# A change to a kernel

A Trainium2 kernel in Tile. Each change is traced through the code before it is run; then its result is given, and at the end why.

## The inputs

From the reference program:

~~~python
D_MODEL = 1024
BATCH = 1
SEQ = 512
DEPTH = 2
GRID_W = 64
CTX_LEN = 256
N_MIXERS = 4
EPS = 1e-6
ROPE_THETA = 10000.0
Q_BLOCK = 128
NEG_INF = -1e30
MLA_HEADS = 16
MLA_NOPE = 64
MLA_ROPE = 32
MLA_QK = MLA_NOPE + MLA_ROPE
MLA_V = 64
MLA_Q_LORA = 384
MLA_KV_LORA = 256
S5_GROUP = 16
S5_GROUPS = D_MODEL // S5_GROUP
S5_STATE = 64
S5_DT_MIN = 1e-3
S5_DT_MAX = 1e-1
NA_HEADS = 16
NA_HEAD_DIM = D_MODEL // NA_HEADS
NA_WIN_H = 8
NA_WIN_W = 16
GQA_HEADS = 8
GQA_KV_HEADS = 2
GQA_HEAD_DIM = D_MODEL // GQA_HEADS
FFN_HIDDEN = -(-(8 * D_MODEL) // (3 * 256)) * 256
kernel_name = 'hybrid_interleaved_mla_s5_natten_gqa_dit'
~~~

The reference program's inputs, by name, type and shape:

~~~text
x: float32 [1, 512, 1024]
c: float32 [1, 1024]
ctx: float32 [1, 256, 1024]
c_ctx: float32 [1024]
ada_w: float32 [2, 1024, 6144]
ada_b: float32 [2, 6144]
norm_mix: float32 [2, 1024]
norm_ffn: float32 [2, 1024]
ffn_w_in: float32 [2, 1024, 5632]
ffn_w_out: float32 [2, 2816, 1024]
mla_w_in: float32 [1, 1024, 672]
mla_g_q: float32 [1, 384]
mla_g_kv: float32 [1, 256]
mla_w_uq: float32 [1, 384, 1536]
mla_w_ukv: float32 [1, 256, 2048]
mla_g_qn: float32 [1, 96]
mla_g_kn: float32 [1, 96]
mla_w_o: float32 [1, 1024, 1024]
s5_a_re: float32 [1, 2, 64, 64]
s5_a_im: float32 [1, 2, 64, 64]
s5_log_dt: float32 [1, 2, 64]
s5_b_re: float32 [1, 2, 64, 64, 16]
s5_b_im: float32 [1, 2, 64, 64, 16]
s5_c_re: float32 [1, 2, 64, 16, 64]
s5_c_im: float32 [1, 2, 64, 16, 64]
s5_d: float32 [1, 1024]
s5_w_glu: float32 [1, 1024, 2048]
na_w_qkv: float32 [0, 1024, 3072]
na_g_qn: float32 [0, 64]
na_g_kn: float32 [0, 64]
na_rpb: float32 [0, 16, 15, 31]
na_w_o: float32 [0, 1024, 1024]
gqa_w_qkv: float32 [0, 1024, 1536]
gqa_g_qn: float32 [0, 128]
gqa_g_kn: float32 [0, 128]
gqa_w_o: float32 [0, 1024, 1024]
~~~

## The kernel

This version passes the check below. Parts that the changes do not touch are left out, as marked.

~~~python
import math
from contextlib import ExitStack
import numpy as np
import concourse.bass as bass
import concourse.tile as tile
from concourse import mybir
from concourse._compat import with_exitstack
F32 = mybir.dt.float32
F32R = mybir.dt.float32r
AF = mybir.ActivationFunctionType
ALU = mybir.AluOpType
AX = mybir.AxisListType
PSUM = bass.MemoryType.PSUM
P = 128
D = 1024
KT = D // P
NL = 512
NC = 256
T = NL + NC
NT = T // P
# ... lines 21 to 30 stand in the diff
NOPE = 64
ROPE = 32
QK = NOPE + ROPE
DV = 64
QL = 384
KVL = 256
HT = 22
HBLK = [(0, 8), (8, 15), (15, 22)]
CONSTS = [("cc", 2 * KT), ("ident", P), ("gnorm", 4 * KT), ("ada_b", 96), ("gqk", 2), ("grope", 4 * ROPE),
          ("s5_d", KT), ("i16", 16)]
@with_exitstack
def trunk_kernel(ctx: ExitStack, tc: tile.TileContext, ins: dict, outs: dict):
    nc = tc.nc
    const = ctx.enter_context(tc.tile_pool(name="const", bufs=1, reuse_waits="tile"))
    wst = ctx.enter_context(tc.tile_pool(name="wst", bufs=1, reuse_waits="tile"))
    def pool(name, **kw):
        return tc.tile_pool(name=name, bufs=1, reuse_waits="tile", **kw)
    banks = ExitStack()
    cur = {}
    def use_banks(name, two, one):
        banks.close()
        cur["pool"] = banks.enter_context(tc.tile_pool(name=name, bufs=1, space=PSUM, reuse_waits="tile"))
        cur["n"] = (two, one)
    def ps2(name):
        return cur["pool"].tile([P, 1024], F32, tag="s2", name=name, bufs=cur["n"][0])
    def ps1(name):
        return cur["pool"].tile([P, 512], F32, tag="s1", name=name, bufs=cur["n"][1])
    use_banks("psum_z", 3, 2)
    def split_by(eng, hi, lo, src, pin=False):
        ins_ = nc.scalar.activation(hi, src, AF.Copy)
        if pin:
            tc.keep_in_program_order(ins_)
        eng.tensor_tensor(lo, src, hi.bitcast(F32), ALU.subtract)
    def split(hi, lo, src, pin=False):
        split_by(nc.vector, hi, lo, src, pin)
    more = {"pool": None}
    def load(src, cols, name, extra=False):
        pool_, tag = (more["pool"], "x") if extra and more["pool"] else (wst, "w")
        raw = pool_.tile([P, cols], F32, tag=f"{tag}_raw", name=f"wr_{name}", bufs=2)
        nc.sync.dma_start(raw, src)
        return raw, cols, name, pool_, tag
    def halve(w):
        raw, cols, name, pool_, tag = w
        hi = pool_.tile([P, cols], F32R, tag=f"{tag}_hi", name=f"wh_{name}", bufs=2)
        lo = pool_.tile([P, cols], F32R, tag=f"{tag}_lo", name=f"wl_{name}", bufs=2)
        split(hi, lo, raw, stream.pinned)
        return hi, lo
    def weight(src, cols, name):
        return halve(load(src, cols, name))
    class Stream:
        def __init__(self, specs):
            self.specs = iter(specs)
            self.loaded, self.split = [], []
            self.held = self.pinned = False
        def ahead(self, depth):
            while len(self.loaded) < depth and not self.held:
                spec = next(self.specs, None)
                if spec is None:
                    self.held = True
                    break
                self.loaded.append(load(*spec))
        def take(self):
            depth = 4 if more["pool"] else 2
            while len(self.split) < depth:
                self.ahead(depth)
                if not self.loaded:
                    break
                self.split.append(halve(self.loaded.pop(0)))
            self.ahead(depth)
            return self.split.pop(0)
# ... lines 101 to 104 left out
    for name_, n_ in CONSTS:
        views[name_] = packed[:, at : at + n_]
        at += n_
# ... lines 108 to 138 left out
    def ada_finish(layer, q, m4, acc=None):
# ... lines 140 to 147 left out
        to, b = (two(m[:, 0:16]), two(b[:, 0:16])) if mixed else (pairs(z[:, 4 * q : 4 * q + 4]) for z in (m, b))
        nc.vector.tensor_tensor(to, got, b.to_broadcast([P, 2, 2, 2]), op=ALU.add)
        if mixed or q in (2, 3) or layer == 0 and q in (8, 9):
            w_, a = (0, 8) if q < 4 else (1, 32)
            k = slice(2 * q, 2 * q + 2) if mixed else slice(4 * q - a, 4 * q - a + 4)
# ... lines 153 to 156 left out
    def ada_m4(layer, q, pool_=None):
        return (pool_ or pm).tile([P, P], F32, tag="ada_m", name=f"adam_{layer}_{q}", bufs=2)
    def ada_step(layer, q, r, w, m4):
        acc = ps1(f"ada_{layer}_{q}_{r}")
        ada_products(acc, w, r, True, True)
        if r == 0:
            nc.scalar.activation(m4, acc[:, 0:P], AF.Copy)
# ... lines 164 to 167 left out
    def ada_rest(pool_):
# ... lines 169 to 180 left out
        for j, (layer, q, h) in enumerate(todo):
# ... lines 182 to 187 left out
            if h == 0:
                m4 = ada_m4(layer, q, pool_)
                nc.scalar.activation(m4, acc[:, 0:P], AF.Copy)
# ... lines 191 to 197 left out
            yield
        ada_finish(*due)
        yield
    def ada_rows(pool_, f0, f1, n_):
        cb = pool_.tile([P, D], F32, tag="ada_c", name=f"ada_c{f0}")
        nc.sync.dma_start(cb, ins["cl"].broadcast_to([P, D]))
        nc.scalar.activation(cb, cb, AF.Silu)
        ws = {}
        def fetch(f):
            if f < f1:
                ws[f] = pool_.tile([P, D], F32, tag="ada_t", name=f"adat_{f}", bufs=n_)
                nc.sync.dma_start(ws[f], ins["ada_t"][f - 24])
        for f in range(f0, f0 + n_):
            fetch(f)
        yield
        for a in range(f0, f1, n_):
            for f in range(a, min(a + n_, f1)):
                w = ws.pop(f)
                tc.keep_in_program_order(nc.vector.scalar_tensor_tensor(
                    w, w, 1.0, cb, op0=ALU.mult, op1=ALU.mult, accum_out=mods[1][:, f, 0:1]))
                fetch(f + n_)
            if a + n_ < f1:
                yield
        m = mods[1][:, f0:f1, 0:1]
        nc.vector.tensor_add(m, m, ada_b[:, 1, f0:f1].unsqueeze(2))
        if f0 == 24:
            a = amods[3][:, :, 0:1]
            nc.vector.tensor_scalar_add(a, mods[1][:, 32:40, 0:1], 1.0)
            nc.vector.tensor_mul(a, a, gnorm[:, 3].unsqueeze(2))
        yield
# ... lines 228 to 250 left out
    class Norm:
# ... lines 252 to 265 left out
        def bcast(self):
# ... lines 267 to 275 left out
            bc = (ps2 if self.n > 512 else ps1)(f"bc{name}")
            dg = self.square(f"dg{name}")
            for i in range(nt):
                d = dg[:, i * P : (i + 1) * P]
                nc.vector.tensor_scalar(d, ident, r[:, i : i + 1], None, op0=ALU.mult)
                self.end = nc.tensor.matmul(bc[:, i * P : (i + 1) * P], ones, d, start=True, stop=True)
            return bc
    def modulate(part, which, shift, hh, hl, bc, tiles):
        v, a, b = part
        for k in range(KT):
            t = tiles[k % len(tiles)](f"hm{which}_{a}_{k}", b - a)
            nc.vector.tensor_mul(t, x[:, k, a:b], bc[:, : b - a])
# ... lines 288 to 311 left out
    with pool("pa") as pa:
# ... lines 313 to 320 left out
        def quad(q):
            acc = ps1(f"ada_0_{q}")
            for r in range(4):
                t = (4 * q + r) % 5
                w = (raw_tile(("w_raw", "w_hi", "w_lo")[t], f"adaw_0_{q}_{r}") if t < 3 else
                     pa.tile([P, 1024], F32, tag="ada", name=f"adaw_0_{q}_{r}", bufs=4))
# ... lines 327 to 329 left out
            nc.scalar.activation(m4, acc[:, 0:P], AF.Copy)
# ... lines 331 to 339 left out
        def x_norm(ci):
            x = xs[ci]
            bc = ps1(f"bc0_{ci}")
# ... lines 343 to 347 left out
            for i in range(2):
                for h in range(2):
                    nc.tensor.matmul(bc[:, 256 + i : 257 + i], sa[:, h, i * P : (i + 1) * P], ones[:, 0:1],
                                     start=(h == 0), stop=(h == 1))
            r = pa.tile([P, 2], F32, tag="rs", name=f"rs0_{ci}", bufs=2)
            nc.vector.tensor_scalar(r, bc[:, 256:258], 1.0 / D, EPS, op0=ALU.mult, op1=ALU.add)
            pow_mhalf(r, r)
            for i in range(2):
                dg = pa.tile([P, P], F32, tag="dg", name=f"dg0_{ci}_{i}", bufs=2)
                nc.vector.tensor_scalar(dg, ident, r[:, i : i + 1], None, op0=ALU.mult)
                nc.tensor.matmul(bc[:, i * P : (i + 1) * P], ones, dg, start=True, stop=True)
            nc.vector.tensor_mul(x, x, bc[:, 0:CH].unsqueeze(1).to_broadcast([P, KT, CH]))
# ... lines 360 to 371 left out
        def z_products(i, z, ks):
            hh, hl = halves[i // 2]
            sl = slice((i % 2) * P, (i % 2 + 1) * P)
# ... lines 375 to 408 left out
        def z_turn(i, zn):
            sl = slice(i * P, (i + 1) * P)
# ... lines 411 to 417 left out
        for i in range(NT):
# ... lines 419 to 437 left out
            if i == NT - 2:
                w0s = [weight(ins["mla_w_ukv"][0], 2 * 512, "ukv0"), weight(ins["mla_w_uq"][0][:, :768], 768, "uq0_0")]
                uq_raw = load(ins["mla_w_uq"][0][:, 768:], 384, "uq0_768")[0]
# ... lines 441 to 447 left out
    with pool("pc") as pc:
        class Group:
# ... lines 450 to 467 left out
            def keys(self, i):
# ... lines 469 to 472 left out
                sl = slice(i * P, (i + 1) * P)
# ... lines 474 to 478 left out
                nc.scalar.activation(kvs, kv.rearrange("p (h d) -> p h d", h=4), AF.Copy)
                ss = self.rstd(kvs[:, :, :NOPE], NOPE, f"k{g}_{i}", kss[:, i : i + 1], 1.0)
                hi = self.v[:, i, :, 0, :]
                nc.scalar.activation(hi, kvs[:, :, NOPE:], AF.Copy)
                nc.gpsimd.tensor_tensor(self.v[:, i, :, 1, :], kvs[:, :, NOPE:], hi.bitcast(F32), ALU.subtract)
                for j in range(2):
                    hs = slice(2 * j, 2 * j + 2)
# ... lines 486 to 491 left out
            def queries(self, i):
# ... lines 493 to 496 left out
                sl = slice(i * P, (i + 1) * P)
                q = ps1(f"q{g}_{i}")[:, :384]
                for k in range(3):
                    qwh, qwl = self.wq[k // 2]
                    ws = slice(384 * (k % 2), 384 * (k % 2) + 384)
# ... lines 502 to 504 left out
                nc.scalar.activation(qs, q.rearrange("p (h d) -> p h d", h=4), AF.Copy)
# ... lines 506 to 520 left out
                for j in range(2):
                    hs = slice(2 * j, 2 * j + 2)
# ... lines 523 to 528 left out
            def normalise(self):
                g, st = self.g, {}
                def start():
                    rec = pr.tile([P, NT, 4], F32, tag="rec", name=f"rec{g}")
                    st["r"] = pr.tile([P, NT, 8], F32, tag="rhl", name=f"rhl{g}")
                    for i in (slice(0, 4), slice(4, NT)):
                        nc.vector.reciprocal(rec[:, i], self.rsum[:, i])
                        split(st["r"][:, i, 0:4].bitcast(F32R), st["r"][:, i, 4:8], rec[:, i])
                def turn(c):
# ... lines 538 to 541 left out
                    nc.scalar.activation(st[c], rt[:8, : 2 * P], AF.Copy)
                def scale(c):
                    bc = ps1(f"rb{g}_{c}").rearrange("p (j t) -> p j t", j=2)
                    for j in range(2):
                        nc.tensor.matmul(bc[:, j], hselr[:, j, :], st[c], start=True, stop=True)
                    o = of[:, 2 * g : 2 * g + 2, 2 * c * P : 2 * (c + 1) * P]
                    nc.vector.tensor_mul(o, o, bc)
                return [start] + [lambda c=c, f=f: f(c) for c in range(3) for f in (turn, scale)]
        class Head:
# ... lines 551 to 553 left out
            def turn(self, j, halves=(0, 1)):
# ... lines 555 to 557 left out
                hi, lo = self.t[j]
                g = gqk[:, j : j + 1]
                for c in halves:
# ... lines 561 to 563 left out
                    cs = slice(384 * c, 384 * c + 384)
                    nc.scalar.activation(hi[:, cs], tp, AF.Copy, scale=g)
                    nc.vector.scalar_tensor_tensor(lo[:, cs], tp, g, hi[:, cs].bitcast(F32),
                                                   op0=ALU.mult, op1=ALU.subtract)
            def scores(self, i):
# ... lines 569 to 571 left out
                sl = slice(i * P, (i + 1) * P)
# ... lines 573 to 585 left out
            def turn_p(self, i, p):
                nkt = NT if i < 4 else 2
                n_ = i % 4
                if n_ == 0:
# ... lines 590 to 592 left out
                for c in range(0, nkt, 3):
# ... lines 594 to 598 left out
                    dh = self.ph[:, c : c + m, n_ * P : (n_ + 1) * P]
                    dl = self.pl[:, c : c + m, n_ * P : (n_ + 1) * P]
                    nc.scalar.activation(dh, pt3, AF.Copy)
                    nc.vector.tensor_sub(dl, pt3, dh.bitcast(F32))
                return (lambda ph=self.ph, pl=self.pl: self.values(i == 5, ph, pl)) if i in (3, 5) else None
            def values(self, isc, ph, pl):
# ... lines 605 to 612 left out
                nc.scalar.activation(o, oo[64:128, :], AF.Copy)
# ... lines 614 to 619 left out
        ada = ada_tasks(0, range(4, QUADS), lambda name: raw_tile("w_raw", name))
        for i, t in enumerate(proj[: NT + 3]):
            t()
            if i in EARLY:
                ada.pop(0)()
            if i == NT:
                head.turn(1)
        head.turn(0, (0,))
        bg0 = proj[NT + 3 :] + [lambda h=head: h.turn(0, (1,))]
# ... lines 629 to 638 left out
        for g in range(4):
            nxt = Group(g + 1) if g < 3 else None
            proj = nxt.tasks() if nxt else []
            for hd in range(4):
                following = Head(grp, hd + 1) if hd < 3 else (Head(nxt, 0) if nxt else None)
                turns = [lambda j=j: following.turn(j) for j in range(2)] if following else []
# ... lines 645 to 653 left out
                if len(ada) > left + 1:
                    bg.insert(1, ada.pop(0))
                if len(ada) > left:
                    bg.append(ada.pop(0))
# ... lines 658 to 670 left out
            advance(0)
        last = prev.normalise()
        for i in (0, 1, 3):
            last[i]()
        while product:
            advance(0)
    mla.close()
    use_banks("psum_b", 3, 2)
    px = ctx.enter_context(pool("px"))
    x = px.tile([P, KT, T], F32, tag="x", name="x")
    nc.scalar.dma_start(x[:, :, :NL], ins["xT"])
    nc.scalar.dma_start(x[:, :, NL:], ins["cT"])
    def residual(acc, part, m, gate):
        v, a, b = part
        nc.vector.scalar_tensor_tensor(x[:, m, a:b], acc, gate[:, m, v : v + 1], x[:, m, a:b],
                                       op0=ALU.mult, op1=ALU.add)
    def accs_for(parts, name, n=1):
        if len(parts) == 1:
            ts = [ps2(f"{name}_{j}") for j in range(0, n, 2)]
            w = parts[0][2] - parts[0][1]
            return [[ts[j // 2][:, 512 * (j % 2) : 512 * (j % 2) + w]] for j in range(n)]
        ts = [ps2(f"{name}_{j}") for j in range(n)]
        return [[t[:, 512 * i : 512 * i + b - a] for i, (_, a, b) in enumerate(parts)] for t in ts]
    def passes(accs, w, ops, i, k, first, last):
        wh, wl = (z[:, i * P : (i + 1) * P] for z in w)
        for st, lo, s, e in ((wh, 0, first, False), (wh, 1, False, False), (wl, 0, False, last)):
            for acc, xs in zip(accs, ops):
                nc.tensor.matmul(acc, st, xs[lo][:, k, :], start=s, stop=e)
    def linear(accs, w, ops, n=KT):
        for k in range(n):
            passes(accs, w, ops, k, k, k == 0, k == n - 1)
    def part_of(t, part):
        return t[:, :, part[1] : part[2]]
    BLOCKS = ([(0, 5), (5, 10), (10, 14), (14, 18), (18, 22)], [(0, 8), (8, 15), (15, 22)])
    def ffn_specs(layer):
        for bi, (b0, b1) in enumerate(BLOCKS[layer]):
            for ht in range(b0, b1):
                for j in range(2):
                    yield ins["ffn_w_in"][layer, ht, j], KT * P, f"wi{layer}_{ht}_{j}", layer * j > 0
            for m in range(KT):
                yield (ins["ffn_w_out"][layer, m, :, b0:b1, :].rearrange("p a b -> p (a b)"), (b1 - b0) * P,
                       f"wo{layer}_{bi}_{m}", layer * m % 2 > 0)
    def specs():
        for p_ in range(2):
            for m in range(KT):
                yield ins["mla_w_o"][m], KT * P, f"wmo{p_}_{m}", m % 2 == 0 and p_ + m > 0
        yield from ffn_specs(0)
        yield None
        for p_ in range(2):
            for m in range(1, KT):
                for j in range(2):
                    yield ins["s5_w_glu"][m, j], KT * P, f"wg{p_}_{m}_{j}", m * j > 0
        yield from ffn_specs(1)
    stream.specs = iter(specs())
    def ffn(layer, parts, pf, first, ops, hooks, norm=None, ahead=None):
        blocks = BLOCKS[layer]
        n = parts[-1][2]
        ub = max(b - a for a, b in blocks)
        gate = mod(layer, 5)
        for bi, (b0, b1) in enumerate(blocks):
            uh = pf.tile([P, ub, n], F32R, tag="uh", name=f"uh{layer}_{bi}")
            ul = pf.tile([P, ub, n], F32R, tag="ul", name=f"ul{layer}_{bi}")
            uops = [(part_of(uh, p_), part_of(ul, p_)) for p_ in parts]
            for ht in range(b0, b1):
                if ht == 0:
                    firsts = first()
                if ht < len(firsts):
                    ab = firsts[ht]
                else:
# ... lines 740 to 745 stand in the diff
                    nc.scalar.activation(sa[:, a:b], acc, AF.Silu)
                    nc.vector.tensor_mul(u[:, a:b], accb, sa[:, a:b])
                split(uh[:, ht - b0, :], ul[:, ht - b0, :], u)
                next(hooks, None)
            for m in range(KT):
                w = stream.take()
                acc, = accs_for(parts, f"fo{layer}_{bi}_{m}")
# ... lines 753 to 759 stand in the diff
                    if m == 3:
                        ahead()
                if layer and b1 == HT:
                    nc.sync.dma_start(outs["out"][:, m, :], x[:, m, :NL])
    def begin(ab, ws, i, ops, ks=range(KT)):
        for k in ks:
            for acc, w in zip(ab, ws):
                passes([acc[i]], w, [ops], k, k, k == 0, k == KT - 1)
    with pool("pd") as pd:
        def pair(name, part, tags):
            return [pd.tile([P, KT, part[2] - part[1]], F32R, tag=f"{t}{part[0]}", name=f"{name}{t}{part[0]}") for t in tags]
        o_ops = [pair("o", p_, ("hh", "hl")) for p_ in PARTS]
        def o_split(i, ks):
            for k in ks:
                split(o_ops[i][0][:, k], o_ops[i][1][:, k], of[:, k, PARTS[i][1] : PARTS[i][2]])
        o_split(0, range(6))
        last[2]()
        last[4]()
        o_split(0, (6, 7))
        last[5]()
        last[6]()
        o_split(1, range(KT))
        right.close()
        ops = []
        with pool("wx") as wx:
            tiles = [lambda nm, n, p_=p_: p_.tile([P, T], F32, tag="sq", name=nm, bufs=2)[:, :n] for p_ in (pd, wx)]
            more["pool"] = wx
            for p_, op in zip(PARTS, o_ops):
                norm = Norm(wx if p_[0] else pd, p_[2] - p_[1], f"1_{p_[0]}", None if p_[0] else T, "sqc" if p_[0] else "sq")
                early = {}
                if p_[0] == 0:
                    for m in range(3):
                        early[m] = accs_for([p_], f"mo{p_[0]}_{m}")[0], stream.take()
                        for k in range(6):
                            passes(*early[m], [op], k, k, k == 0, False)
                for m in range(KT):
                    if m in early:
                        acc, w = early[m]
                        for k in (6, 7):
                            passes(acc, w, [op], k, k, False, k == 7)
                    else:
                        acc, = accs_for([p_], f"mo{p_[0]}_{m}")
                        linear(acc, stream.take(), [op])
                    residual(acc[0], p_, m, mod(0, 2))
                    norm.add(m, x[:, m, p_[1] : p_[2]])
                if p_[0]:
                    f0 = accs_for(PARTS, "f0_0", 2), [stream.take() for _ in range(2)]
                    begin(*f0, 0, ops[0], range(5))
                hp = pair("h", p_, ("hh", "hl"))
                bc = norm.bcast()
                modulate(p_, 1, mod(0, 3), *hp, bc, tiles)
                ops.append(hp)
            norm1 = norm
            more["pool"] = None
        with pool("pf0") as pf:
            def first():
                ab, ws = f0
                with tc.issue_after(norm1.end.ins):
                    begin(ab, ws, 0, ops[0], range(5, KT))
                begin(ab, ws, 1, ops[1])
                return [ab]
            pp = right.enter_context(pool("pp", side="right"))
            def hooks0():
# ... lines 823 to 831 stand in the diff
                pq_ = right.enter_context(pool("ps5w", side="right"))
                mix["pool"] = pq_
                mix["params"] = s5_params(nc, pq_, sp)
# ... lines 835 to 841 stand in the diff
                    raw = load(ins["s5_w_glu"][0, j], KT * P, f"wg0_0_{j}")[0]
# ... lines 843 to 849 stand in the diff
                for a, v, c in chunk_columns(x[:, 0, :]):
                    nc.vector.tensor_scalar(hw[:, :, c], a, amods[2][:, 0, v : v + 1], None, op0=ALU.mult)
                mix["ht"] = ps2("s5ht0")
                for t in range(8):
                    nc.tensor.transpose(mix["ht"][:, t * P : (t + 1) * P], hw[:, t, :], ident)
                group = pq_.tile([P, 8], F32, tag="s0g", name="s0g")
                nc.vector.tensor_reduce(group, ident.rearrange("p (g c) -> p g c", c=16), AX.X, ALU.add)
                sg = pq_.tile([P, KT, 8, 2], F32, tag="s0s", name="s0s")
                for v in range(2):
                    nc.vector.tensor_tensor(sg[:, :, :, v], group.unsqueeze(1).to_broadcast([P, KT, 8]),
                                            mod(1, 0)[:, :, v : v + 1].to_broadcast([P, KT, 8]), ALU.mult)
                sel = pq_.tile([P, 16, 8], F32, tag="s0e", name="s0e")
                nc.vector.tensor_copy(sel, views["i16"].unsqueeze(2).to_broadcast([P, 16, 8]))
                sp_ = ps1("s0p")
                nc.tensor.matmul(sp_[:, 0 : 16 * KT], sel.rearrange("p c s -> p (c s)"),
                                 sg.rearrange("p k g v -> p (k g v)"), start=True, stop=True)
                mix["shift"] = pq_.tile([P, KT, 8, 2], F32, tag="s0t", name="s0t")
                nc.vector.tensor_copy(mix["shift"].rearrange("p k g v -> p (k g v)"), sp_[:, 0 : 16 * KT])
            def chunk_roots(norm):
                ss = ps1("ss2")
                for j, src in enumerate(norm.apart):
                    for t in range(8):
                        for q, o in enumerate((NL + 32 * t, 64 * t, 64 * t + 32, NL + 32 * t)):
                            nc.tensor.matmul(ss[32 * q : 32 * q + 32, t : t + 1], src[:, o : o + 32], ones[:, 0:1],
                                             start=(j == 0 and t == 0), stop=(j == LASTS and t == 7),
                                             tile_position=(0, 32 * q), skip_group_check=True)
                r = mix["r"] = mix["pool"].tile([P, 8], F32, tag="s0r", name="s0r")
                nc.vector.tensor_scalar(r, ss[:, 0:8], 1.0 / D, EPS, op0=ALU.mult, op1=ALU.add)
                pow_mhalf(r, r)
            sp, mix = {}, {}
            it = hooks0()
            norm = Norm(pd, T, "2")
            ffn(0, PARTS, pf, first, ops, it, norm, ahead)
        chunk_roots(norm)
    with pool("pg") as pg:
        def pair_tile(name):
            return pg.tile([P, 2, 2, NL], F32R, tag="pair", name=name, bufs=KT // 2)
        third = [pair_tile(f"s5_2_{j}").bitcast(F32).rearrange("p a b c -> p (a b c)") for j in range(3)]
        pairs = []
        class Gated:
            def __init__(self, lo, a, b):
                self.lo, self.a, self.b = lo, a, b
            def __getitem__(self, at):
                return pairs[at[1] // 2][:, self.lo, at[1] % 2, self.a : self.b]
        gated = lambda a, b: (Gated(0, a, b), Gated(1, a, b))
        with pool("ps5") as pq:
            def glu_ahead(kt):
                if kt == 3:
                    stream.held = False
                    stream.ahead(2)
                if kt == KT - 1:
                    both.extend(accs_for([(0, 0, NL)], "gl_0", 2))
                    first_unit(range(6))
            def first_unit(ks):
                for k in ks:
                    for acc, w in zip(both, mix["w0"]):
                        passes(acc, w, [gated(0, NL)], k, k, k == 0, k == KT - 1)
            both = []
            s5_mixer(tc, nc, pq, ps1, ps2, ins, x, ones, amods[2], mod(1, 0), sp, mix, ident, third, lambda kt: pairs.append(pair_tile(f"g{kt}")) or pairs[-1], glu_ahead, split)
            first_unit((6, 7))
        right.close()
        with pool("ph", side="right") as ph, ExitStack() as wx:
            more["pool"] = wx.enter_context(pool("wx1"))
            hh = ph.tile([P, KT, NL], F32R, tag="hh", name="hh_f1")
            hl = ph.tile([P, KT, NL], F32R, tag="hl", name="hl_f1")
            tiles = [lambda nm, n: ph.tile([P, n], F32, tag="hm", name=nm, bufs=4)]
            for p_ in HALVES:
                _, a, b = p_
                norm = Norm(ph, b - a, f"3_{a}")
                for m in range(KT):
# ... lines 920 to 939 left out
            with pool("pf1") as pf:
                ffn(1, [(0, 0, NL)], pf, first1, [(hh, hl)], ada_rows(pf, 40, 48, 2))
    banks.close()
def s5_prep(nc, const, pp, ps1, ins, ident, dsk, i16, sp):
# ... lines 944 to 949 left out
    V = nc.vector
    ts, tt, stt = V.tensor_scalar, V.tensor_tensor, V.scalar_tensor_tensor
# ... lines 952 to 955 left out
    def horner(out, x, cs):
        ts(out, x, cs[0], None, op0=ALU.mult)
        for c in cs[1:]:
# ... lines 959 to 979 left out
    yield
# ... lines 981 to 1005 left out
    V.memset(apr[:, 0, :], 1.0)
    V.memset(api[:, 0, :], 0.0)
# ... lines 1008 to 1022 left out
    yield
# ... lines 1024 to 1027 left out
    V.reciprocal(rd, rd)
# ... lines 1029 to 1039 left out
    tt(r8, r8, r8, ALU.mult)
    tt(r8, r8, r8, ALU.mult)
    sp["r8"] = r8
    hr, hi = new((P, 9, n), "hr"), new((P, 9, n), "hi")
    gr, gi = new((P, 12, n), "gr"), new((P, 12, n), "gi")
    ts(sin[:, 32:64], sin[:, 32:64], -1.0, None, op0=ALU.mult)
    cr, ci = cos, sin
    for j in range(3):
        tt(r, cr, cr, ALU.mult)
        tt(r2, ci, ci, ALU.mult)
        stt(q, cr, 2.0, ci, op0=ALU.mult, op1=ALU.mult)
        tt(hr[:, 1, :], r, r2, ALU.subtract)
        V.tensor_copy(hi[:, 1, :], q)
        cr, ci = hr[:, 1, :], hi[:, 1, :]
    for xr, xi in ((hr, hi), (gr, gi)):
        V.memset(xr[:, 0, :], 1.0)
        V.memset(xi[:, 0, :], 0.0)
    times(hr, hi, 2, 1, 1)
    times(hr, hi, 3, 1, 2)
    times(hr, hi, 5, 1, 4)
    V.tensor_copy(gr[:, 1, :], hr[:, 8, :])
    V.tensor_copy(gi[:, 1, :], hi[:, 8, :])
    times(gr, gi, 2, 1, 1)
    times(gr, gi, 3, 1, 2)
    times(gr, gi, 5, 1, 4)
    times(gr, gi, 9, 1, 3)
    yield
    dram = lambda name, shape: nc.dram_tensor(name, shape, F32, kind="Internal").ap()
    sp["en"] = dram("s5_en", [KT, P, 2, 2 * 4 * 96])
    sp["win"] = dram("s5_win", [KT, P, 2, 1024])
    sp["wout"] = dram("s5_wout", [KT, P, 2, 2, 512])
    sp["e"] = dram("s5_e", [KT, P, 240])
    sp["t"] = dram("s5_t", [KT, P, 1024])
    bds = []
    for j in range(2):
        bd = [pp.tile([P, 4, 32], F32, tag=f"bd{j}{c}", name=f"bd{j}{c}") for c in range(2)]
        for b in bd:
            nc.gpsimd.memset(b, 0.0)
        bds.append(bd)
    def outer(eng, a, b, shape, tiles, conj=False):
        full = [P, 4, *shape]
        ar, ai = (z.unsqueeze(3).to_broadcast(full) for z in a)
        br, bi = (z.unsqueeze(2).to_broadcast(full) for z in b)
        cnt[0] += 1
        t1, t2 = (pp.tile(full, F32, tag=f"ot{j}", name=f"ot{j}_{cnt[0]}") for j in range(2))
        orr, oi = tiles
        eng.tensor_tensor(t1, ar, br, ALU.mult)
        eng.tensor_tensor(t2, ai, bi, ALU.mult)
        eng.tensor_tensor(orr, t1, t2, ALU.add if conj else ALU.subtract)
        eng.tensor_tensor(t1, ar, bi, ALU.mult)
        eng.tensor_tensor(t2, ai, br, ALU.mult)
        eng.tensor_tensor(oi, t2, t1, ALU.subtract if conj else ALU.add)
    qp = lambda z: z.rearrange("p x q -> p q x")
    made = {}
    def load(kt, d):
        bc = made["bc", kt, d] = pp.tile([P, 4, 4, 16], F32, tag="bc", name=f"bc{kt}_{d}", bufs=4)
        nc.sync.dma_start(bc, ins["s5_bc"][kt, d])
    def elements(kt, d):
        cs = slice(32 * d + 4 * kt, 32 * d + 4 * kt + 4)
        bc = made["bc", kt, d]
        ts(bc[:, 3], bc[:, 3], -1.0, None, op0=ALU.mult)
        b3, t3 = ([new((P, 4, 16), f"{x}{c}") for c in range(2)] for x in ("bb", "bt"))
        f3 = [z[:, cs].unsqueeze(2).to_broadcast([P, 4, 16]) for z in (fr, fi)]
        tt(t3[0], bc[:, 0], f3[0], ALU.mult)
        tt(t3[1], bc[:, 1], f3[1], ALU.mult)
        tt(b3[0], t3[0], t3[1], ALU.subtract)
        tt(t3[0], bc[:, 1], f3[0], ALU.mult)
        tt(t3[1], bc[:, 0], f3[1], ALU.mult)
        tt(b3[1], t3[0], t3[1], ALU.add)
# ... lines 1109 to 1124 stand in the diff
        v = made["v", kt, d]
        for c in range(2):
            for g in range(2):
                half, rows = (c, slice(64 * g, 64 * g + 64)) if d in APART else (g, slice(64 * c, 64 * c + 64))
                nc.sync.dma_start(sp["wout"][kt, rows, d, half],
                                  v[c][64 * g : 64 * g + 64].rearrange("p a b x -> p (a b x)"))
    def matrices(kt, d):
        w, v, bc, bd = made.pop(("w", kt, d)), made.pop(("v", kt, d)), made.pop(("bc", kt, d)), bds[d]
        if d == 0:
            made["e", kt] = pp.tile([P, 240], F32, tag="e", name=f"e{kt}"), new((P, 16), "ed")
        e, k0 = made["e", kt]
        wts = made["wts", kt, d] = new((P, 2, 4 * P), "big", 3)
        for h in range(2):
            wt = ps1(f"wt{kt}_{d}_{h}")
            for q_ in range(2):
                for c in range(2):
                    o = (2 * q_ + c) * P
                    nc.tensor.transpose(wt[:, o : o + P], w[c][:, 2 * h + q_].rearrange("p a b -> p (a b)"), ident)
            nc.scalar.activation(wts[:, h], wt, AF.Copy)
        kps = ps1(f"kps{kt}_{d}")
        for c in range(2):
            for part in range(2):
                for q_ in range(4):
                    out, tp = slice(32 * q_, 32 * q_ + 32), dict(tile_position=(0, 32 * q_), skip_group_check=True)
                    if part == 0:
                        nc.tensor.matmul(kps[out, 0:P], bd[c][:, q_, :], v[c][:, q_].rearrange("p a b -> p b a"),
                                         start=(c == 0), stop=False, **tp)
                    else:
                        nc.tensor.matmul(kps[out, P : P + 16], bd[c][:, q_, :], bc[:, 2 + c, q_, :],
                                         start=False, stop=(c == 1), **tp)
        if d == 0:
            nc.scalar.activation(e[:, 128:240], kps[:, 0:112], AF.Copy)
            stt(k0, i16, dsk[:, kt : kt + 1], kps[:, P : P + 16], op0=ALU.mult, op1=ALU.add)
        else:
            nc.scalar.activation(e[:, 0:112], kps[:, 16:P], AF.Copy)
            tt(e[:, 112:128], k0, kps[:, P : P + 16], ALU.add)
    def store_matrices(kt, d):
        nc.sync.dma_start(sp["win"][kt, :, d, :], made.pop(("wts", kt, d)).rearrange("p a b -> p (a b)"))
        if d == 1:
            nc.sync.dma_start(sp["e"][kt], made.pop(("e", kt))[0])
    def toeplitz(kt, d):
        if d == 0:
            return
        tr_ = made["tr", kt] = new((P, 8, 8, 16), "big", 3)
        er = sp["e"][kt].rearrange("(g c) x -> c g x", c=16)
        for s in range(8):
            nc.sync.dma_start(tr_[s : P : 8].rearrange("p g t c -> p g (t c)"), er[:, :, (7 - s) * 16 : (7 - s) * 16 + P])
    def turn(kt, d):
        if d == 0:
            return
        tr_, to = made.pop(("tr", kt)), new((P, 8, 16, 8), "big", 3)
        for j in range(2):
            gs = slice(4 * j, 4 * j + 4)
            nc.scalar.activation(to[:, gs].rearrange("p g c t -> p g t c"), tr_[:, gs], AF.Copy)
        made["to", kt] = to
    def store_turned(kt, d):
        if d == 1:
            nc.sync.dma_start(sp["t"][kt], made.pop(("to", kt)).rearrange("p g c t -> p (g c t)"))
    units = [(kt, d) for kt in range(KT) for d in range(2)]
# ... lines 1184 to 1195 stand in the diff
        if kt in tiles:
            return tiles.pop(kt)
        if where is None:
            win = pq.tile([P, 2, 4, 2, P], F32, tag="win", name=f"s5win{kt}", bufs=2)
            wout = pq.tile([P, 2, 2, 4, P], F32, tag="wout", name=f"s5wout{kt}", bufs=2)
            en = pq.tile([P, 2, 2, 4, 96], F32, tag="en", name=f"s5en{kt}", bufs=2)
        else:
            win = where[0].rearrange("p (d q c x) -> p d q c x", d=2, q=4, c=2)
            wout = where[1].rearrange("p (d c q x) -> p d c q x", d=2, c=2, q=4)
            en = where[2][:, : 2 * 2 * 4 * 96].rearrange("p (d c q j) -> p d c q j", d=2, c=2, q=4)
        tm = pq.tile([P, 8, P], F32, tag="tm", name=f"s5t{kt}", bufs=2)
        nc.sync.dma_start(win.rearrange("p d q c x -> p d (q c x)"), sp["win"][kt])
        nc.sync.dma_start(en.rearrange("p d c q j -> p d (c q j)"), sp["en"][kt])
        nc.sync.dma_start(wout.rearrange("p d c q x -> p d c (q x)"), sp["wout"][kt])
        nc.sync.dma_start(tm.rearrange("p g x -> p (g x)"), sp["t"][kt])
        tiles[kt] = win, wout, en, tm
        return tiles[kt]
    return get
def chunk_columns(z):
    lat, con = (a.rearrange("p (s j) -> p s j", s=8) for a in (z[:, :NL], z[:, NL:]))
    return (lat, 0, slice(32, 96)), (con, 1, slice(0, 32)), (con, 1, slice(96, P))
def s5_mixer(tc, nc, pq, ps1, ps2, ins, x, ones, amod, shift, sp, mix, ident, third, pair, background, split):
    V, G = nc.vector, nc.gpsimd
    st = {}
    params = mix["params"]
    decay = []
    for d in range(2):
        ts = [pq.tile([P, 4, 96], F32, tag=f"dec{d}_{j}", name=f"dec{d}_{j}") for j in range(2)]
        for t in ts:
            G.memset(t[:, :, 95 * d : 95 * d + 1], 0.0)
        decay.append(ts)
    def feed(kt):
        hs = pq.tile([P, P, 8], F32, tag="hs", name=f"s5hs{kt}")
        if kt:
            hw = mix["pool"].tile([P, 8, P], F32, tag="hw", name=f"hw{kt}")
            for a, v, c in chunk_columns(x[:, kt, :]):
                nc.scalar.activation(hw[:, :, c], a, AF.Copy, scale=amod[:, kt, v : v + 1])
            ht = ps2(f"s5ht{kt}")
            for s in range(8):
                nc.tensor.transpose(ht[:, s * P : (s + 1) * P], hw[:, s, :], ident)
            for s in range(8):
                nc.scalar.activation(hs[:, :, s], ht[:, s * P : (s + 1) * P], AF.Copy, scale=mix["r"][:, s : s + 1])
        else:
            V.tensor_tensor(hs, mix["ht"].rearrange("p (s x) -> p x s", s=8),
                            mix["r"].unsqueeze(1).to_broadcast([P, P, 8]), ALU.mult)
        up = ps2(f"s5up{kt}")
        for g in range(8):
            nc.tensor.transpose(up[:, g * P : (g + 1) * P], hs[:, 16 * g : 16 * g + 16, :].rearrange("p c s -> p (c s)"), ident)
        u = pq.tile([P, 8, P], F32, tag="u", name=f"s5u{kt}", bufs=3)
        sh = mix["shift"][:, kt]
        cols = lambda z: (z[:, :, 32:96], z.rearrange("p g (a j) -> p g a j", j=32)[:, :, ::3, :])
        for v, (o, a) in enumerate(zip(cols(u), cols(up.rearrange("p (g j) -> p g j", g=8)))):
            if kt:
                for g in range(8):
                    nc.scalar.activation(o[:, g], a[:, g], AF.Identity, bias=sh[:, g, v : v + 1])
            else:
                s_ = sh[:, :, v : v + 1]
                V.tensor_tensor(o, a, (s_.unsqueeze(3) if v else s_).to_broadcast(list(o.shape)), ALU.add)
        st[kt] = u
    def drive(kt, d):
        u = st[kt]
        if d == 0:
            st["m", kt] = params(kt)
        win, wout, en, tm = st["m", kt]
        xp = ps2(f"s5x_{kt}_{d}")
        xx = xp.rearrange("p (c z) -> p c z", c=2)[:, :, :384].rearrange("p c (q j) -> p c q j", q=4)
        o = 32 * d
        for c in range(2):
            for q in range(4):
# ... lines 1265 to 1270 left out
        V.tensor_mul(both.rearrange("p e c q j -> p e c (q j)"), flat(xx).unsqueeze(1).to_broadcast([P, 2, 2, 384]),
# ... lines 1272 to 1276 left out
        tc.keep_in_program_order(nc.scalar.activation(decay[d][kt % 2][:, :, 1 - d : 96 - d], r, AF.Copy))
        st["p", d] = pa, er_, ei_
    def scan(kt, d):
# ... lines 1280 to 1282 left out
        for c in range(2):
            V.tensor_tensor_scan(flat(go[:, c]), flat(decay[d][kt % 2]), flat(pa[:, c]), 0.0, ALU.mult, ALU.add)
        wsl = slice(1, 65) if d else slice(31, 95)
# ... lines 1286 to 1288 left out
        V.tensor_mul(ta, gw, er_)
        G.tensor_tensor(tb, gw, ei_, ALU.mult)
        h = pq.tile([P, 2, 4, 64], F32, tag="h", name=f"s5h_{kt}_{d}", bufs=4)
        if d in APART:
            V.tensor_sub(h[:, 0], ta[:, 0], tb[:, 1])
            G.tensor_tensor(h[:, 1], tb[:, 0], ta[:, 1], ALU.add)
        else:
            for g in range(2):
                sl = slice(64 * g, 64 * g + 64)
                V.tensor_sub(h[0:64, g], ta[sl, 0], tb[sl, 1])
                G.tensor_tensor(h[64:128, g], tb[sl, 0], ta[sl, 1], ALU.add)
        st["h", kt, d] = h
    def readout(kt):
        _, wout, _, tm = st.pop(("m", kt))
        u, hs = st.pop(kt), [st.pop(("h", kt, d)) for d in range(2)]
        y = [ps1(f"s5y{kt}_{o}")[:, : 2 * P].rearrange("p (g x) -> p g x", g=2) for o in range(2)]
        for h_ in range(2):
            for o in range(2):
                for ga in range(2):
                    g = 4 * ga + 2 * h_ + o
                    nc.tensor.matmul(y[o][64 * ga : 64 * ga + 64, h_, :], u[:, g, 32:96], tm[:, g, :],
                                     start=True, stop=False, tile_position=(0, 64 * ga))
            for d in range(2):
                if d in APART:
                    for c in range(2):
                        for o, ga in ((0, 0), (1, 1), (0, 1), (1, 0)):
                            rows, q = slice(64 * o, 64 * o + 64), 2 * ga + h_
                            nc.tensor.matmul(y[o][64 * ga : 64 * ga + 64, h_, :], hs[d][rows, c, q, :], wout[rows, d, c, q, :],
                                             start=False, stop=(d + c == 2), tile_position=(64 * o, 64 * ga))
                else:
                    for o in range(2):
                        for ga in range(2):
                            q = 2 * ga + h_
                            nc.tensor.matmul(y[o][64 * ga : 64 * ga + 64, h_, :], hs[d][:, o, q, :], wout[:, d, o, q, :],
                                             start=False, stop=(d == 1), tile_position=(0, 64 * ga))
        if kt % 2 == 0:
            st["ys"] = pq.tile([P, 2, 512], F32, tag="ys", name=f"s5ys{kt}")
        ys = st["ys"].rearrange("p k (g o x) -> p k o g x", o=2, x=P)
        for o in range(2):
            nc.scalar.activation(ys[:, kt % 2, o], y[o], AF.Gelu_apprx_tanh)
        if kt % 2 == 0:
            return
        ys = st["ys"]
        yt = ps2(f"s5yt{kt}")
        yc = ys.rearrange("p k (x t) -> p t (k x)", t=8)
        for t in range(8):
            nc.tensor.transpose(yt[:, t * P : (t + 1) * P], yc[:, t, :], ident)
        yt = yt.rearrange("p (t a j) -> p a t j", t=8, a=2)
        g = pair(kt)
        split(*(g[:, j].rearrange("p a (t j) -> p a t j", t=8) for j in range(2)), yt)
    params(2, third)
    feed(0)
    for kt in range(KT):
# ... lines 1342 to 1347 left out
        if kt:
            readout(kt - 1)
# ... lines 1350 to 1353 left out
    readout(KT - 1)
# ... lines 1355 to 1359 left out
def prepare(i):
# ... lines 1361 to 1382 left out
    gr = np.stack([gq[NOPE:], gk[NOPE:], gq[NOPE:][sw], gk[NOPE:][sw]])
    o["grope"] = np.ascontiguousarray(np.broadcast_to(gr[None], (P, 4, ROPE)))
# ... lines 1385 to 1422 left out
def kernel(**inputs):
    import concourse.bacc as _bacc
    import concourse.tile as _tile
    from concourse.bass_utils import run_bass_kernel_spmd as _run
# ... lines 1427 to 1437 left out
~~~

## The check

Each version is built for the chip and then run in the instruction-level simulator with its race detector on. The run must end, and the outputs must be finite and agree with the reference within bounds. A version can fail by a data race, a semaphore race, a deadlock, NaN or inf, wrong values, a read of memory that it has not written, or a refusal by the build. The simulator fills memory that was never written with NaN and refuses most reads of bytes that still belong to an earlier tile. Tile gives a tile its slot at its first write; tiles of one tag take their slots in the order in which the code first writes them, while other ready work may be reordered; a deadlock over slots is found when the kernel is built. The race detector takes semaphore waits and drains, with what follows from them, as order. Queue order serves between TensorE's matmuls and transposes, except in the row-tile case below; on another engine it does not order a compute instruction's write after an earlier compute instruction's read, whatever the distance. It also counts as data races, when nothing orders them, two engines on one PSUM bank and 32-partition quadrant, reads included; two matmuls from different row tiles of one tiling mode into one bank and quadrant; and two Pool instructions in which different Q7 cores both read or both write the same 16 partitions, the cores being counted from each operand's start partition. A wait on an engine's compute instruction covers its earlier compute instructions. Most reads of SBUF or PSUM bytes last written under another tensor's name are refused, padding included.

## Change 1, to the kernel above

~~~diff
--- before.py
+++ after.py
@@ -21,10 +21,10 @@
 EPS = 1e-6
 SKEW = 2
 SHARE = (4, 4, 3)
-EXTRA = (1, 4, 6)
+EXTRA = ((0, 1, 2, 3, 4, 5, 6, 7), (1, 4, 6))
 QUADS = 10
 LASTS = 2
-HOOKS = 28
+HOOKS = 80
 APART = (0, 1)
 EARLY = (1, 2, 3, 4, 5, 6, 7, 8)
 HEADS = 16
@@ -740,6 +740,8 @@
                     ab = accs_for(parts, f"f{layer}_{ht}", 2)
                     for acc in ab:
                         linear(acc, stream.take(), ops)
+                        if layer == 0:
+                            next(hooks, None)
                 sa = pf.tile([P, n], F32, tag="sa", name=f"sa{layer}_{ht}", bufs=1)
                 u = pf.tile([P, n], F32, tag="u", name=f"u{layer}_{ht}", bufs=1 + layer)
                 for acc, accb, (_, a, b) in zip(*ab, parts):
@@ -753,7 +755,7 @@
                 linear(acc, w, uops, b1 - b0)
                 for z, p_ in zip(acc, parts):
                     residual(z, p_, m, gate)
-                if m in EXTRA:
+                if m in EXTRA[layer]:
                     next(hooks, None)
                 if norm is not None and b1 == HT:
                     norm.add(m, x[:, m, :])
@@ -823,9 +825,10 @@
                 prep = s5_prep(nc, const, pp, ps1, ins, ident, views["s5_d"], views["i16"], sp)
                 ada = ada_rest(pp)
                 for j in range(HOOKS):
-                    for _ in range(25 * (j + 1) // HOOKS - 25 * j // HOOKS):
+                    for _ in range(67 * (j + 1) // HOOKS - 67 * j // HOOKS):
                         next(prep, None)
-                    next(ada, None)
+                    if j % 4 == 0:
+                        next(ada, None)
                     yield
                 assert next(prep, None) is None and next(ada, None) is None
                 right.close()
@@ -835,7 +838,9 @@
                 for kt in range(2):
                     mix["params"](kt)
                 with pool("rows", side="right") as pv:
-                    yield from ada_rows(pv, 24, 40, 3)
+                    for _ in ada_rows(pv, 24, 40, 3):
+                        for _ in range(3):
+                            yield
                 pq_ = right.enter_context(pool("ps5v", side="right"))
                 mix["w0"] = []
                 for j in range(2):
@@ -843,7 +848,8 @@
                     w = [pq_.tile([P, KT * P], F32R, tag=f"w0{c}{j}", name=f"w0{c}{j}") for c in "hl"]
                     split_by(nc.gpsimd, *w, raw)
                     mix["w0"].append(w)
-                    yield
+                    for _ in range(3):
+                        yield
             def ahead():
                 pq_ = mix["pool"]
                 hw = pq_.tile([P, 8, P], F32, tag="hw", name="hw0")
@@ -1109,16 +1115,20 @@
         bd = bds[d]
         for c in range(2):
             for g in range(2):
-                nc.gpsimd.tensor_copy(bd[c][64 * g : 64 * g + 64, :, 16 * g : 16 * g + 16],
-                                      b3[c][64 * g : 64 * g + 64])
+                nc.scalar.activation(bd[c][64 * g : 64 * g + 64, :, 16 * g : 16 * g + 16],
+                                     b3[c][64 * g : 64 * g + 64], AF.Copy)
         ps = [qp(z[:, 0:8, cs] if d else z[:, 0:8, cs][:, ::-1, :]) for z in (apr, api)]
         w = made["w", kt, d] = [new((P, 4, 16, 8), f"w{c}", 2) for c in range(2)]
         outer(V, b3, ps, (16, 8), w)
+    def readout(kt, d):
+        cs, bc = slice(32 * d + 4 * kt, 32 * d + 4 * kt + 4), made["bc", kt, d]
         ps = [qp(z[:, 1:9, cs][:, ::-1, :] if d else z[:, 1:9, cs]) for z in (apr, api)]
         v = made["v", kt, d] = [new((P, 4, 16, 8), f"v{c}", 2) for c in range(2)]
-        outer(nc.gpsimd, [bc[:, 2], bc[:, 3]], ps, (16, 8), v, True)
+        outer(V, [bc[:, 2], bc[:, 3]], ps, (16, 8), v, True)
+    def phases(kt, d):
+        cs = slice(32 * d + 4 * kt, 32 * d + 4 * kt + 4)
         en = made["en", kt, d] = new((P, 2, 4, 12, 8), "en")
-        outer(nc.gpsimd, [qp(z[:, :, cs]) for z in (gr, gi)], [qp(z[:, 0:8, cs]) for z in (hr, hi)], (12, 8),
+        outer(V, [qp(z[:, :, cs]) for z in (gr, gi)], [qp(z[:, 0:8, cs]) for z in (hr, hi)], (12, 8),
               [en[:, 0], en[:, 1]])
     def store(kt, d):
         nc.sync.dma_start(sp["en"][kt, :, d, :], made.pop(("en", kt, d)).rearrange("p c a b x -> p (c a b x)"))
@@ -1184,12 +1194,14 @@
     for unit in units[:2]:
         load(*unit)
     yield
-    line = [(5, store_turned), (4, turn), (3, toeplitz), (2, store_matrices), (1, store), (-2, load), (1, matrices), (0, elements)]
+    line = [[(5, store_turned), (4, turn), (3, toeplitz), (2, store_matrices), (1, store), (-2, load), (0, elements)],
+            [(1, matrices), (0, readout)], [(0, phases)]]
     for n_ in range(len(units) + 5):
-        for lag, f in line:
-            if 0 <= n_ - lag < len(units):
-                f(*units[n_ - lag])
-        yield
+        for part in line:
+            for lag, f in part:
+                if 0 <= n_ - lag < len(units):
+                    f(*units[n_ - lag])
+            yield
 def s5_params(nc, pq, sp):
     tiles = {}
     def get(kt, where=None):
~~~

### Trace

1. Hunks in order.
 - Constants: `EXTRA` becomes one tuple per layer (eight m values for layer 0), and `HOOKS` goes from 28 to 80.
 - `ffn`, ht loop: a `next(hooks, None)` after each `linear` when `layer == 0`, inside the `else` branch.
 - `ffn`, m loop: the test reads `EXTRA[layer]`.
 - `hooks0`: prep is advanced 67 times over 80 trips, and ada every fourth trip.
 - `ada_rows` wrapper: each of its yields becomes three.
 - `w0` loop: each weight is followed by three yields instead of one.
 - `elements`: the copy into `bd` moves from Pool to ScalarE. `outer` for `v` and `en` moves from Pool to VectorE, in the new functions `readout` and `phases`.
 - `line`: three parts per step, with a yield after each. Tags touched: `bc` (4), `w`/`v` (2), `en`, `big` (3), `e`, `ot0`/`ot1`.

2. Prep yields. Before: the two early bare `yield`s, the one after `times(gr, gi, 9, 1, 3)`, the one after the first loads, then 16 + 5 = 21 trips, giving 25, the old constant. After: 4 + 21 × 3 = 67, the new constant. The sum over j of `67 * (j + 1) // 80 - 67 * j // 80` telescopes to 67. The 68th call, in the assert, runs to the end. This closes.

3. Ada calls. `if j % 4 == 0` over j = 0..79 gives 20 calls plus one in the assert, where there were 28 plus one. The assert cannot detect a remainder, since the generator yields None. `todo` is left out. The printed pieces suggest layer 0 quads 10–11 and layer 1 quads 0–5 (`ada_rows` starts at column 24), but the number of pieces per quad is not printed, so this stays open.

4. Does `gate = mod(0, 5)` arrive before the first residual? Ht 0..4 now make 1 + 4 × 3 = 13 hook calls, so j = 0..12 and ada has advanced at j = 0, 4, 8, 12: four times, where it was five. The fifth comes at j = 16, the call after m = 3, before the m = 4 residual. If each quad takes two pieces and finishes on the next one, columns 40–43 are done by the third call and 44–47 by the fifth, in time. Those lines are left out, so the point is not decided.

5. Reordering in `line`.
 - `elements(n)` now precedes `matrices(n-1)`. It writes `bds[d]` with the other d, and `matrices(n)` reads its own `bd` at step n+1 part 1, before `elements(n+2)`.
 - `bc` live at step n after the load: n-1, n, n+1, n+2, four with `bufs=4`; n-2 was popped by `matrices(n-2)` in step n-1.
 - `w`: n-1 and n live, two slots.
 - `v`: `readout(n)` comes after `matrices(n-1)` in part 1; `store(n)` and `matrices(n)` read it in step n+1.
 - `en`: written in part 2, and stored in part 0 of the next step by `made.pop(("en", kt, d))`.
 - `e`: stored at 2kt+3 in part 0, remade at 2kt+3 in part 1.

 All close.

6. Engine legality. `nc.scalar.activation(bd[c][64 * g : ...], b3[c][64 * g : ...], AF.Copy)` is SBUF to SBUF, fp32, 64 partitions from 0 or 64. The off-diagonal zeros still come from `nc.gpsimd.memset(b, 0.0)`, and Tile adds the wait across engines. `outer(V, ...)` uses SBUF operands at partition 0. The ot tiles no longer pass between Pool and VectorE. These are legal.

7. Hook calls available in layer 0. `first()` returns `[ab]`, so `len(firsts)` is 1 and ht 0 takes `ab = firsts[ht]`, skipping the inner hooks: one call. Ht 1..21 go through `else`. `accs_for(parts, ..., 2)` with two PARTS returns two entries, so two inner calls plus the one after `split`: 21 × 3 = 63. The out loops cover five blocks of eight m values, all in `EXTRA[0]`: 40. Total 1 + 63 + 40 = 104. Method check on the old code: 22 + 5 × 3 = 37.

8. Hook calls needed. `ada_rows(pv, 24, 40, 3)`: one yield after the fetches; a = 24, 27, 30, 33, 36 satisfy `a + n_ < f1` (five yields), while a = 39 gives 42 and does not; one final yield. That is 7. Old need: 28 + 7 + 2 = 37, equal to the calls available, with the second w0 made on call 37. New yields: 80 + 7 × 3 + 2 × 3 = 107, against 104 calls. Are the missing three only trailing idle yields?

9. Running the end by hand.
 - Calls 1..80 are the HOOKS trips.
 - Call 81 closes prep, opens `ps5w` and starts `ada_rows`; yields 81..101 belong to it, its last work being on call 99.
 - Call 102 leaves `rows`, opens `ps5v`, sets `mix["w0"] = []`, and makes j = 0: load, `split_by(nc.gpsimd, *w, raw)`, append.
 - Calls 103 and 104 only pass the idle yields of `for _ in range(3)`.
 - Call 105 would make j = 1.

 The last block has 96 calls behind it before m = 0 (64 + 32), so m = 7 is call 104. Call 105 never comes: `it` goes only to `ffn(0, ...)`, and `chunk_roots(norm)` follows without any `next(it)`. So `mix["w0"]` holds one pair.

10. Is `ahead` still safe? It is called at m = 3 of the last block, after call 100, past call 81, so `mix["pool"]` exists. The `ada_rows` columns 24–39 are complete by call 99. These close; only the second gate weight is missing.

11. What reads the missing weight? `both.extend(accs_for([(0, 0, NL)], "gl_0", 2))` makes one two-bank PSUM tile with halves 0:512 and 512:1024. `first_unit` runs `for acc, w in zip(both, mix["w0"])`; with one entry zip stops without error after the first half, both for `range(6)` and for `(6, 7)`. No matmul writes `both[1]`. The stream cannot supply it: `for m in range(1, KT)` in `specs` starts the GLU weights at m = 1, so unit 0 depends on `w0` alone. The consumer is among the left-out lines of the HALVES loop, but the GLU's unit 0 needs both accumulators and `both` is built for that use.

12. What does such a read meet? The `s2` slots were used by `s5ht`, `s5up`, `s5x` and `s5yt`, so columns 512:1024 of the slot hold bytes last written under another tensor's name. The check refuses that read. The Trainium skill's PSUM page says that nothing resets PSUM data and that a matmul changes only what it writes, so the half is not cleared by its neighbour's `start`: the clearing covers status bits of its own 2 KiB bank.

13. Weighing. The certain fault is the count: 104 calls against 105 needed for the second `w0`, on every schedule. It leaves half of `gl_0` unwritten, and reading it is a read of another tile's data. The ada timing in steps 3 and 4 is only possible, resting on left-out lines. The reordering and engine moves close. The forecast is a refused read of unwritten PSUM in the GLU's first unit.

Verdict before the run: it reads memory that it has not written, or goes out of bounds (chance of passing: 4 in 100).

### Result

The version read memory that it had not written, or went out of bounds.

~~~text
RuntimeError: Attempt to read data for psum tensor gl_0_0_13677 (id: 701) accessed memory that's potentially conflicting with
  - s5yt5_13556 (line 55, id: 696)
~~~

## Trying a fix

Steps 7 to 9 and 11 found this fault: 104 hook calls against the 105 that the second `w0` needs, so `both[1]` is never written. The message's `gl_0_0_13677` is that accumulator tile, and its unwritten half still belongs to `s5yt5_13556`. The repair has to make j = 1 by call 104; dropping idle yields does so.

~~~diff
--- before.py
+++ after.py
@@ -849,6 +849,5 @@
                     split_by(nc.gpsimd, *w, raw)
                     mix["w0"].append(w)
-                    for _ in range(3):
-                        yield
+                    yield
             def ahead():
                 pq_ = mix["pool"]
~~~

Calls 1 to 101 stay as they are; call 102 makes j = 0, call 103 makes j = 1 and call 104 only ends the generator. Both halves of `gl_0` then get their matmuls. The two `w_raw` loads now fall after m = 5 and m = 6 of the last block, where the stream holds at most one unsplit weight, so a slot deadlock is unlikely. A second fault hidden behind the refused read, in the left-out ada lines or the races, remains possible. Chance of passing: 88 in 100.

The patched version passed the check.

The run confirms that making the second `w0` pair by call 103 is enough, and that nothing hidden behind the refused read fails in the simulator; the patched version was not run on a chip. The patch cures the fault. It gives up only the extra spacing of the two `w0` pairs, which stand one call apart again. `HOOKS`, at 79, is another place to mend; nothing printed asserts that `it` reached its last work.

## Why change 1 failed

Most reads of bytes last written under another tensor's name are refused; the rule comes from the check's text. The reading line is left out. What protected these lines before the change was an exact fit: 22 + 15 = 37 calls met 28 + 7 + 2 = 37 yields. A chip would be harmed too (not run): the code never computes that half of the GLU's first unit, and the Trainium skill's PSUM page says that PSUM data is not reset.

The trace in hindsight. Steps 7 to 9 decided it, and their counts hold; step 11 then found the silent `zip`, and step 12 the stale `s2` slot. Steps 3 and 4 left the `ada_rest` timing open because its lines are left out. The patched version keeps `HOOKS = 80` and the same ada calls, 20 plus one, and it passes, so in the simulator that doubt is settled. Step 11 rested on left-out lines for the consumer of the second accumulator; the message shows that the tile is read, though it does not name the half.

To carry over. When yields are added to a generator driven by `next(hooks, None)`, count the calls up to its last real piece of work, because a shortage of calls raises no error where nothing asserts that this work was reached. Check whether a consumer such as `zip` then shortens silently and leaves an accumulator unwritten.
